# A change to a kernel

A Trainium2 kernel in Tile for eight cores. Each change is traced through the code before it is run; then its result is given, and at the end why.

## The inputs

From the reference program:

~~~python
D_MODEL = 1024
BATCH = 1
SEQ = 256
DEPTH = 1
D_MIX = D_MODEL
N_MIXERS = 4
GROUP_W = D_MIX // N_MIXERS
CONF_KERNEL = 31
CONF_GROUPS = 4
GN_EPS = 1e-5
SCONV_KERNEL = 3
ATT_HEADS = 4
HEAD_DIM = GROUP_W // ATT_HEADS
MOBA_BLOCK = 256
MOBA_TOP_K = 3
Q_BLOCK = 128
LRU_BLOCKS = 4
LRU_BLOCK_W = GROUP_W // LRU_BLOCKS
LRU_CONV = 4
LRU_C = 8.0
D_FF = 4 * D_MODEL
RMS_EPS = 1e-6
CONF_COLS = 2 * GROUP_W
SC_COLS = 3 * GROUP_W
ATT_COLS = 3 * GROUP_W
LRU_COLS = 2 * GROUP_W
IN_COLS = CONF_COLS + SC_COLS + ATT_COLS + LRU_COLS
kernel_name = "hybrid_parallel_groups_moba_rglru_conv"
_drawn_inputs = setup_float32
def setup_float32(seed: int = 0) -> dict:
    key = jax.random.key(0)
    ks = jax.random.split(key, 24)
    f32 = jnp.float32
    def nrm(k, shape, scale):
        return jax.random.normal(k, shape, f32) * scale
    def gain(k, shape):
        return 1.0 + 0.05 * jax.random.normal(k, shape, f32)
    u = jax.random.uniform(ks[20], (DEPTH, GROUP_W), f32, 0.9, 0.999)
    base = u ** (1.0 / LRU_C)
    lru_lam = jnp.log(base) - jnp.log1p(-base)
    return {
        "x": jax.random.normal(ks[0], (BATCH, SEQ, D_MODEL), f32),
        "pre_mix_g": gain(ks[1], (DEPTH, D_MODEL)),
        "w_in": nrm(ks[2], (DEPTH, D_MODEL, IN_COLS), D_MODEL ** -0.5),
        "conf_dw_w": nrm(ks[3], (DEPTH, CONF_KERNEL, GROUP_W), CONF_KERNEL ** -0.5),
        "conf_dw_b": nrm(ks[4], (DEPTH, GROUP_W), 0.02),
        "conf_gn_g": gain(ks[5], (DEPTH, GROUP_W)),
        "conf_gn_b": nrm(ks[6], (DEPTH, GROUP_W), 0.02),
        "sconv_w": nrm(ks[7], (DEPTH, SCONV_KERNEL, GROUP_W), SCONV_KERNEL ** -0.5),
        "lru_conv_w": nrm(ks[8], (DEPTH, LRU_CONV, GROUP_W), LRU_CONV ** -0.5),
        "lru_conv_b": nrm(ks[9], (DEPTH, GROUP_W), 0.02),
        "lru_wa": nrm(ks[10], (DEPTH, LRU_BLOCKS, LRU_BLOCK_W, LRU_BLOCK_W), LRU_BLOCK_W ** -0.5),
        "lru_ba": nrm(ks[11], (DEPTH, GROUP_W), 0.02),
        "lru_wx": nrm(ks[12], (DEPTH, LRU_BLOCKS, LRU_BLOCK_W, LRU_BLOCK_W), LRU_BLOCK_W ** -0.5),
        "lru_bx": nrm(ks[13], (DEPTH, GROUP_W), 0.02),
        "lru_lam": lru_lam,
        "w_out": nrm(ks[14], (DEPTH, D_MIX, D_MODEL), D_MIX ** -0.5),
        "post_mix_g": gain(ks[15], (DEPTH, D_MODEL)),
        "pre_mlp_g": gain(ks[16], (DEPTH, D_MODEL)),
        "mlp_w1": nrm(ks[17], (DEPTH, D_MODEL, D_FF), D_MODEL ** -0.5),
        "mlp_w2": nrm(ks[18], (DEPTH, D_FF, D_MODEL), D_FF ** -0.5),
        "post_mlp_g": gain(ks[19], (DEPTH, D_MODEL)),
    }
def setup_float32(seed=0):
    import zlib
    import numpy as np
    out = dict(_drawn_inputs(seed))
    spreads = {}
    factors = {'conf_dw_b': 3.614, 'conf_gn_b': 7.267, 'lru_ba': 59.076, 'lru_bx': 35.296}
    for name, (base, spread) in spreads.items():
        noise = np.random.default_rng([zlib.crc32(name.encode()), seed]).standard_normal(out[name].shape)
        drawn = base * np.exp(spread * noise) if base else spread * noise
        out[name] = __import__('jax').numpy.asarray(drawn.astype(out[name].dtype))
    for name, factor in factors.items():
        out[name] = (out[name] * factor).astype(out[name].dtype)
    return out
def setup_inputs():
    return {k: jnp.asarray(v).astype(jnp.bfloat16) for k, v in setup_float32(0).items()}
~~~

## The kernel

This version passes the check below.

~~~python
import concourse.bass as bass
from concourse import mybir
from concourse.libnrt import ArmIdentity
E = mybir.EngineType
AF = mybir.ActivationFunctionType
OP = mybir.AluOpType
AX = mybir.AxisListType
BF = mybir.dt.bfloat16
F32 = mybir.dt.float32
GROUPS = [list(range(8))]
_RANK = [ArmIdentity(k, n=128).logical % 8 for k in range(128)]
ALIKE = [x for x in range(1, 128) if all(_RANK[k] == _RANK[k ^ x] for k in range(128))]
ARM_ENGINES = [E.PE, E.DVE, E.Activation, E.Pool, E.SP]
NEG = -1.0e30
LN1P = [.9999964239, -.4998741238, .3317990258, -.2407338084, .1676540711, -.0953293897, .0360884937, -.0064535442]
def input_shard_spec():
    a8 = ("core_a", "core_b", "hbm")
    g4 = ("core_a", "core_b")
    vec = (None, g4)
    return {
        "w_in": (None, None, "hbm"),
        "conf_dw_w": (None, None, g4), "conf_dw_b": vec, "conf_gn_g": vec, "conf_gn_b": vec,
        "sconv_w": (None, None, g4), "lru_conv_w": (None, None, g4), "lru_conv_b": vec,
        "lru_wa": (None, g4, None, None), "lru_ba": vec, "lru_wx": (None, g4, None, None),
        "lru_bx": vec, "lru_lam": vec,
        "mlp_w1": (None, None, a8), "mlp_w2": (None, a8, None),
    }
def kernel(tc, ins, outs):
    nc = tc.nc
    V, S, P, T, SY = nc.vector, nc.scalar, nc.gpsimd, nc.tensor, nc.sync
    x = ins["x"][0]
    w_in = ins["w_in"][0]
    with tc.sbuf_pool(name="sb", bufs=1) as sb, tc.psum_pool(name="ps", bufs=1) as pp:
        def st(name, shape, dt=BF):
            return sb.tile(shape, dt, name=name)
        bank = [pp.tile([128, 512], F32, name=f"bank{i}") for i in range(8)]
        def pbf(i):
            return bank[i][:].bitcast(BF)
        xt = st("xt", [128, 2, 1024])
        wt = st("wt", [128, 8, 320])
        wo = st("wo", [128, 8, 1024])
        w1 = st("w1", [128, 8, 512])
        w2 = st("w2", [128, 4, 1024])
        hT = st("hT", [128, 8, 256])
        sqj = st("sqj", [128, 1024])
        sqk = st("sqk", [128, 1024])
        ident = st("ident", [128, 128])
        ones = st("ones", [128, 256])
        tri = st("tri", [128, 128])
        rows = st("rows", [8, 128])
        gcol = st("gcol", [128, 8], F32)
        ss = st("ss", [128, 2], F32)
        mhalf = st("mhalf", [128, 2], F32)
        ss2 = st("ss2", [128, 2], F32)
        rst = st("rst", [128, 2], F32)
        diag = st("diag", [128, 2, 128])
        rbc = st("rbc", [128, 256], F32)
        y = st("y", [128, 256])
        yr = st("yr", [128, 8, 32])
        xres = st("xres", [128, 256])
        xg = st("xg", [128, 256])
        gpm = st("gpm", [128, 256], F32)
        gpl = st("gpl", [128, 256], F32)
        gpo = st("gpo", [128, 256], F32)
        gp2 = st("gp2", [128, 256], F32)
        gall = st("gall", [4, 3, 256])
        gsel = st("gsel", [4, 128])
        msel = st("msel", [128, 32], F32)
        bsel = st("bsel", [128, 128])
        rsel = st("rsel", [128, 2, 32])
        epsn = st("epsn", [128, 1], F32)
        crow = st("crow", [64, 64])
        crov = st("crov", [8, 64])
        crol = st("crol", [8, 64])
        vcol = st("vcol", [128, 16], F32)
        lamc = st("lamc", [64, 1])
        ln_ = st("ln_", [64, 8], F32)
        ccol = st("ccol", [128, 64], F32)
        ctap = st("ctap", [128, 32])
        cmat = st("cmat", [128, 64])
        hsel = st("hsel", [128, 2])
        lconv = st("lconv", [128, 16, 64])
        sdiag = st("sdiag", [128, 3, 64])
        ua = st("ua", [128, 256])
        ub = st("ub", [128, 256])
        uc = st("uc", [128, 256])
        zb = st("zb", [128, 288])
        th = st("th", [128, 256])
        sq = st("sq", [128, 128])
        bc = st("bc", [128, 4], F32)
        gv = st("gv", [128, 2], F32)
        gr = st("gr", [128, 2], F32)
        f0 = st("f0", [128, 128], F32)
        f1 = st("f1", [128, 128], F32)
        f2 = st("f2", [128, 128], F32)
        f3 = st("f3", [128, 128], F32)
        f4 = st("f4", [128, 128], F32)
        f5 = st("f5", [128, 128], F32)
        h0 = st("h0", [128, 128], F32)
        hc = st("hc", [128, 1], F32)
        tr = st("tr", [128, 128])
        ti = st("ti", [128, 128])
        xc = st("xc", [128, 128])
        gs = st("gs", [128, 128])
        g1 = st("g1", [128, 128])
        g2 = st("g2", [128, 128])
        g3 = st("g3", [128, 128])
        gg = st("gg", [128, 128])
        wld = st("wld", [64, 2, 64])
        wab = st("wab", [128, 2, 128])
        qa = st("qa", [128, 256])
        ka = st("ka", [128, 256])
        pe_ = st("pexp", [128, 384])
        pt = st("ptT", [128, 384])
        vv = st("vv", [128, 2, 64])
        nm = st("nm", [128, 2], F32)
        sm = st("sm", [128, 2], F32)
        rsm = st("rsm", [128, 2], F32)
        sp = st("sp", [128, 4], F32)
        gate = st("gate", [128, 16])
        dmy = st("dmy", [128, 2], F32)
        def warm(n, w=256):
            for _ in range(n):
                T.matmul(bank[7][:, 0:w], lhsT=ones[:, 0:128], rhs=ones[:, 0:w], start=True, stop=True)
        with tc.manual_schedule(engines={E.PE, E.DVE, E.Activation, E.Pool, E.SP}):
            V.memset(ones[:], 1.0)
            V.memset(crow[:], 0.0)
            V.memset(crov[:], 0.0)
            V.memset(crol[:], 0.0)
            V.memset(dmy[:], 1.0)
            V.memset(epsn[:], 1e-6)
            V.memset(mhalf[:], -0.5)
            V.memset(zb[:], 0.0)
            SY.dma_start(out=xt[:, 0, :], in_=x[0:128, :])
            S.dma_start(out=xt[:, 1, :], in_=x[128:256, :])
            P.dma_start(out=rows[:], in_=ins["pre_mix_g"][0].rearrange("(k p) -> k p", p=128))
            S.dma_start(out=crow[0:31, :], in_=ins["conf_dw_w"][0])
            S.activation(dmy[:, 0:1], dmy[:, 0:1], AF.Exp)
            pid = SY.partition_id()
            wk = w_in.rearrange("(k p) f -> p k f", p=128)
            wtv = wt[:].rearrange("p k (i f) -> p k i f", i=5)
            base = (pid // 2) * 64
            first = base + (pid % 2) * 768
            second = base + (1 - pid % 2) * 768
            for i, off in enumerate((first, first + 256, second, second + 256, base + 512)):
                SY.dma_start(out=wtv[:, :, i], in_=wk[:, :, bass.ds(off, 64)])
            P.affine_select(out=ident[:], in_=ones[:, 0:128], pattern=[[-1, 128]], compare_op=OP.is_equal,
                            fill=0.0, base=0, channel_multiplier=1)
            P.dma_start(out=lamc[:], in_=ins["lru_lam"][0].unsqueeze(1))
            P.dma_start(out=crow[32:36, :], in_=ins["lru_conv_w"][0])
            for i, nme in enumerate(["lru_conv_b", "lru_ba", "lru_bx"]):
                P.dma_start(out=crol[i:i + 1, :], in_=ins[nme][:, :])
            P.dma_start(out=wld[:, 0, :], in_=ins["lru_wa"][0, 0])
            P.dma_start(out=wld[:, 1, :], in_=ins["lru_wx"][0, 0])
            for i, nme in enumerate(["conf_dw_b", "conf_gn_g", "conf_gn_b"]):
                SY.dma_start(out=crov[i:i + 1, :], in_=ins[nme][:, :])
            SY.dma_start(out=crov[4:7, :], in_=ins["sconv_w"][0])
            for i, nme in enumerate(["post_mix_g", "pre_mlp_g", "post_mlp_g"]):
                SY.dma_start(out=gall[:, i, :], in_=ins[nme][0].rearrange("(j f) -> j f", j=4))
            wov = ins["w_out"][0].rearrange("(s m g c) d -> s m g c d", s=2, m=2, g=4)
            for g_ in range(4):
                for s_ in range(2):
                    SY.dma_start(out=wo[0:64, 2 * g_ + s_, :], in_=wov[s_, 0, g_])
                    SY.dma_start(out=wo[64:128, 2 * g_ + s_, :], in_=wov[s_, 1, g_])
            for j in range(4):
                V.tensor_copy(gsel[:, 32 * j:32 * j + 32], ident[0:4, j:j + 1].to_broadcast([4, 32]))
            warm(12)
            T.transpose(pbf(5)[:, 0:8], rows[:], ident[0:8, 0:8])
            for aid in tc.SwitchCoreId([E.PE, E.DVE, E.Activation, E.Pool], n=128, alike=ALIKE):
                r = aid.logical % 8
                g, kind = r // 2, r % 2
                def vcols(src):
                    for hh in range(2):
                        T.transpose(pbf(6)[hh * 64:hh * 64 + 64, 512:520], src[:], ident[0:8, 0:8])
                    V.tensor_copy(vcol[:, 0:8], pbf(6)[:, 512:520])
                if kind == 0:
                    V.memset(cmat[:], -1.0 / 64)
                    V.memset(hsel[:], 0.0)
                    V.memset(ctap[:], 0.0)
                    V.memset(hsel[0:64, 0:1], 1.0 / 64)
                    V.memset(hsel[64:128, 1:2], 1.0 / 64)
                    V.tensor_tensor(cmat[0:64, :], cmat[0:64, :], ident[0:64, 0:64], op=OP.add)
                    V.tensor_tensor(cmat[64:128, :], cmat[64:128, :], ident[64:128, 64:128], op=OP.add)
                else:
                    V.memset(wab[:], 0.0)
                    S.activation(ln_[:, 0:1], lamc[:], AF.Abs)
                    S.activation(ln_[:, 1:2], ln_[:, 0:1], AF.Exp, scale=-1.0)
                    P.tensor_scalar(ln_[:, 2:3], ln_[:, 1:2], LN1P[7], LN1P[6], op0=OP.mult, op1=OP.add)
                    for a_ in LN1P[5::-1]:
                        P.tensor_scalar(ln_[:, 2:3], ln_[:, 2:3], ln_[:, 1:2], a_, op0=OP.mult, op1=OP.add)
                    P.tensor_scalar(ln_[:, 3:4], lamc[:], -1.0, 0.0, op0=OP.mult, op1=OP.max)
                for t in range(2):
                    V.scalar_tensor_tensor(sqk[:, 0:512], xt[:, t, 0:512], 1.0, xt[:, t, 0:512], op0=OP.mult, op1=OP.mult,
                                           accum_out=ss[:, t:t + 1])
                    S.activation(sqj[:, 0:512], xt[:, t, 512:1024], AF.Square, accum_out=ss2[:, t:t + 1])
                for t in range(2):
                    for k in range(8):
                        b, o = k // 4, (k % 4) * 256
                        T.transpose(pbf(b)[:, o + t * 128:o + t * 128 + 128], xt[:, t, k * 128:(k + 1) * 128], ident[:])
                V.tensor_tensor(ss[:], ss[:], ss2[:], op=OP.add)
                V.tensor_copy(gcol[:], pbf(5)[:, 0:8])
                V.tensor_scalar(rst[:], ss[:], 1.0 / 1024, 1e-6, op0=OP.mult, op1=OP.add)
                P.tensor_tensor(rst[:], rst[:], mhalf[:], op=OP.pow)
                for k in range(4):
                    V.tensor_scalar(hT[:, k, :], pbf(0)[:, k * 256:k * 256 + 256], gcol[:, k:k + 1], None, op0=OP.mult)
                    S.activation(hT[:, 4 + k, :], pbf(1)[:, k * 256:k * 256 + 256], AF.Copy, scale=gcol[:, 4 + k:5 + k])
                for hh in range(2):
                    T.transpose(pbf(6)[hh * 64:hh * 64 + 64, 0:64], crow[:], ident[0:64, 0:64])
                for j in range(4):
                    T.matmul(bank[7][32 * j:32 * j + 32, 256:512], lhsT=ident[:, 32 * (r % 4):32 * (r % 4) + 32],
                             rhs=xt[:, r // 4, 256 * j:256 * j + 256], start=True, stop=True, tile_position=(0, 32 * j))
                psA, psB, ps3 = bank[2][:, 0:256], bank[3][:, 0:256], bank[4][64:128, 0:256]
                if kind == 1:
                    vcols(crol)
                for k in (0, 4, 1, 5, 2, 6, 3, 7):
                    T.matmul(psA, lhsT=wt[:, k, 0:128], rhs=hT[:, k, :], start=k == 0, stop=k == 7)
                for t in range(2):
                    V.tensor_scalar(diag[:, t, :], ident[:], rst[:, t:t + 1], None, op0=OP.mult)
                for t in range(2):
                    T.matmul(bank[5][:, t * 128:t * 128 + 128], lhsT=ones[:, 0:128], rhs=diag[:, t, :], start=True, stop=True)
                V.tensor_copy(ccol[:], pbf(6)[:, 0:64])
                if kind == 1:
                    for hh in range(2):
                        q = slice(hh * 64, hh * 64 + 64)
                        V.tensor_copy(wab[q, :, q], wld[:])
                    V.tensor_scalar(bc[:, 0:2], vcol[:, 1:3], 0.5, None, op0=OP.mult)
                S.copy(rbc[:], bank[5][:, 0:256])
                if kind == 0:
                    V.tensor_scalar(ctap[0:64, 0:31], ccol[0:64, 0:31], 0.5, None, op0=OP.mult)
                    V.tensor_scalar(ctap[64:128, 0:30], ccol[64:128, 1:31], 0.5, None, op0=OP.mult)
                    tapv = ctap[:].rearrange("p (i two) -> p i two", two=2)
                    for hf in range(2):
                        P.tensor_tensor(lconv[:, 8 * hf:8 * hf + 8, :], cmat[:].unsqueeze(1).to_broadcast([128, 8, 64]),
                                        tapv[:, 8 * hf:8 * hf + 8, 0:1].to_broadcast([128, 8, 64]), op=OP.mult)
                    V.tensor_tensor(ua[:], psA, rbc[:], op=OP.mult)
                    S.activation(th[0:64, :], ua[64:128, :], AF.Tanh, scale=0.5)
                    for k in range(8):
                        T.matmul(psB, lhsT=wt[:, k, 128:256], rhs=hT[:, k, :], start=k == 0, stop=k == 7)
                    V.scalar_tensor_tensor(zb[0:64, 30:286], th[0:64, :], 1.0, ua[0:64, :], op0=OP.add, op1=OP.mult)
                    V.tensor_copy(zb[64:128, 29:285], zb[0:64, 30:286])
                    for k in range(4):
                        T.matmul(ps3, lhsT=wt[:, k, 256:320], rhs=hT[:, k, :], start=k == 0, stop=False)
                    vcols(crov)
                    V.tensor_copy(sq[0:64, 0:1], vcol[0:64, 0:1])
                    V.tensor_scalar(bc[:, 1:3], vcol[:, 1:3], 0.5, None, op0=OP.mult)
                    psc = bank[0][:, 0:128]
                    for hh in range(2):
                        T.matmul(bank[6][hh * 64:hh * 64 + 64, 300:301], lhsT=cmat[0:64, :], rhs=sq[0:64, 0:1],
                                 start=True, stop=True)
                    V.tensor_tensor(ub[64:128, :], psB[0:64, :], rbc[0:64, :], op=OP.mult)
                    V.tensor_tensor(uc[64:128, :], psB[64:128, :], rbc[64:128, :], op=OP.mult)
                    V.tensor_tensor(th[64:128, :], ub[64:128, :], uc[64:128, :], op=OP.mult)
                    for i in range(3):
                        V.tensor_scalar(sdiag[64:128, i, :], ident[64:128, 64:128], vcol[64:128, 4 + i:5 + i],
                                        None, op0=OP.mult)
                    V.tensor_copy(bc[:, 0:1], bank[6][:, 300:301])
                    for i in range(16):
                        for hh in range(2):
                            T.matmul(bank[0][hh * 64:hh * 64 + 64, 0:128], lhsT=lconv[:, i, :],
                                     rhs=zb[:, 2 * i + 128 * hh:2 * i + 128 * hh + 128], start=i == 0, stop=i == 15)
                    for k in range(4, 8):
                        T.matmul(ps3, lhsT=wt[:, k, 256:320], rhs=hT[:, k, :], start=False, stop=k == 7)
                    S.activation(sq[:], psc, AF.Square, bias=bc[:, 0:1])
                    S.activation(f1[:], psc, AF.Identity, bias=bc[:, 0:1])
                    T.matmul(bank[1][:, 0:2], lhsT=sq[:], rhs=hsel[:], start=True, stop=True)
                    V.tensor_scalar(gv[:], bank[1][:, 0:2], 1e-5, None, op0=OP.add)
                    P.tensor_tensor(gr[:], gv[:], mhalf[:], op=OP.pow)
                    pss = bank[6][64:128, 0:256]
                    T.matmul(pss, lhsT=sdiag[64:128, 2, :], rhs=th[64:128, :], start=True, stop=False)
                    T.matmul(bank[6][64:128, 1:256], lhsT=sdiag[64:128, 1, :], rhs=th[64:128, 0:255], start=False, stop=False)
                    T.matmul(bank[6][64:128, 2:256], lhsT=sdiag[64:128, 0, :], rhs=th[64:128, 0:254], start=False, stop=True)
                    V.tensor_tensor(ub[64:128, :], ps3, rbc[64:128, :], op=OP.mult)
                    V.tensor_scalar(diag[:, 0, :], ident[:], gr[:, 0:1], None, op0=OP.mult)
                    S.activation(diag[:, 1, :], ident[:], AF.Copy, scale=gr[:, 1:2])
                    for hh in range(2):
                        T.matmul(bank[5][hh * 64:hh * 64 + 64, 0:128], lhsT=ones[:, 0:64], rhs=diag[:, hh, :],
                                 start=True, stop=True)
                    V.tensor_tensor(y[64:128, :], pss, ub[64:128, :], op=OP.mult)
                    V.tensor_tensor(f2[:], f1[:], bank[5][:, 0:128], op=OP.mult)
                    S.activation(f3[:], f2[:], AF.Tanh, scale=bc[:, 1:2], bias=bc[:, 2:3])
                    V.tensor_scalar(f4[:], f2[:], bc[:, 1:2], bc[:, 2:3], op0=OP.mult, op1=OP.add)
                    for hh in range(2):
                        q = slice(hh * 64, hh * 64 + 64)
                        V.scalar_tensor_tensor(y[0:64, hh * 128:hh * 128 + 128], f3[q, :], 1.0, f4[q, :],
                                               op0=OP.add, op1=OP.mult)
                    S.activation(dmy[:, 1:2], dmy[:, 1:2], AF.Sqrt)
                else:
                    for i in range(2):
                        V.tensor_scalar(lconv[0:64, i, :], ident[0:64, 0:64], ccol[0:64, 32 + 2 * i:33 + 2 * i],
                                        None, op0=OP.mult)
                        V.tensor_scalar(lconv[64:128, i, :], ident[64:128, 64:128], ccol[64:128, 33 + 2 * i:34 + 2 * i],
                                        None, op0=OP.mult)
                    V.tensor_scalar(ln_[:, 4:5], ln_[:, 2:3], ln_[:, 1:2], ln_[:, 3:4], op0=OP.mult, op1=OP.add)
                    for hh in range(2):
                        q = slice(hh * 64, hh * 64 + 64)
                        V.tensor_scalar(sp[q, 0:1], ln_[:, 4:5], 4.0, None, op0=OP.mult)
                        V.tensor_scalar(sp[q, 1:2], ln_[:, 4:5], -4.0, None, op0=OP.mult)
                    P.memset(tri[:], 0.0)
                    P.affine_select(out=tri[:], in_=tri[:], pattern=[[-1, 128]], compare_op=OP.is_ge,
                                    fill=NEG, base=0, channel_multiplier=1)
                    P.memset(qa[64:65, :], 2.0 ** (-2.0 * (g + 1)))
                    P.iota(ka[64:65, :], pattern=[[1, 256]], base=0, channel_multiplier=0,
                           allow_small_or_imprecise_dtypes=True)
                    V.tensor_tensor(zb[0:64, 3:259], psA[0:64, :], rbc[0:64, :], op=OP.mult)
                    V.tensor_copy(zb[64:128, 2:258], zb[0:64, 3:259])
                    for hh in range(2):
                        V.tensor_tensor(gs[hh * 64:hh * 64 + 64, :], psA[64:128, hh * 128:hh * 128 + 128],
                                        rbc[64:128, hh * 128:hh * 128 + 128], op=OP.mult)
                    for k in range(4):
                        T.matmul(psB, lhsT=wt[:, k, 128:256], rhs=hT[:, k, :], start=k == 0, stop=k == 7)
                    for hh in range(2):
                        for i in range(2):
                            T.matmul(bank[6][hh * 64:hh * 64 + 64, 128:256], lhsT=lconv[:, i, :],
                                     rhs=zb[:, 2 * i + 128 * hh:2 * i + 128 * hh + 128], start=i == 0, stop=i == 1)
                    S.activation(xc[:], bank[6][:, 128:256], AF.Identity, bias=vcol[:, 0:1])
                    for k in range(4, 8):
                        T.matmul(psB, lhsT=wt[:, k, 128:256], rhs=hT[:, k, :], start=k == 0, stop=k == 7)
                    T.matmul(bank[7][:, 0:128], lhsT=wab[:, 0, :], rhs=xc[:], start=True, stop=True)
                    T.matmul(bank[5][:, 256:384], lhsT=wab[:, 1, :], rhs=xc[:], start=True, stop=True)
                    S.activation(tr[:], bank[7][:, 0:128], AF.Tanh, scale=0.5, bias=bc[:, 0:1])
                    S.activation(f0[:], tr[:], AF.Exp, scale=sp[:, 1:2], bias=sp[:, 1:2])
                    S.activation(f1[:], tr[:], AF.Tanh, scale=sp[:, 0:1], bias=sp[:, 0:1])
                    S.activation(ti[:], bank[5][:, 256:384], AF.Tanh, scale=0.5, bias=bc[:, 1:2])
                    P.tensor_tensor(g1[:], gs[:], gs[:], op=OP.mult)
                    P.tensor_scalar(g1[:], g1[:], 0.044715, 1.0, op0=OP.mult, op1=OP.add)
                    P.tensor_tensor(g2[:], g1[:], gs[:], op=OP.mult)
                    V.scalar_tensor_tensor(qa[0:64, :], psB[0:64, :], 0.125, rbc[0:64, :], op0=OP.mult, op1=OP.mult)
                    V.tensor_tensor(ka[0:64, :], psB[64:128, :], rbc[64:128, :], op=OP.mult)
                    s0, s1 = bank[0][:, 0:128], bank[1][:, 0:256]
                    T.matmul(s0, lhsT=qa[0:65, 0:128], rhs=ka[0:65, 0:128], start=True, stop=False)
                    T.matmul(s1, lhsT=qa[0:65, 128:256], rhs=ka[0:65, :], start=True, stop=False)
                    T.matmul(s0, lhsT=ident[:], rhs=tri[:], start=False, stop=True)
                    T.matmul(bank[1][:, 128:256], lhsT=ident[:], rhs=tri[:], start=False, stop=True)
                    for t in range(2):
                        for k in range(8):
                            T.matmul(bank[4][:, t * 64:t * 64 + 64], lhsT=hT[:, k, t * 128:t * 128 + 128],
                                     rhs=wt[:, k, 256:320], start=k == 0, stop=k == 7)
                    V.scalar_tensor_tensor(f5[:], ti[:], 1.0, xc[:], op0=OP.add, op1=OP.mult)
                    V.tensor_reduce(nm[:, 0:1], s0, axis=AX.X, op=OP.max, negate=True)
                    V.tensor_reduce(nm[:, 1:2], s1, axis=AX.X, op=OP.max, negate=True)
                    V.tensor_tensor(f2[:], f0[:], f0[:], op=OP.mult)
                    V.scalar_tensor_tensor(f3[:], f2[:], 1.0, f1[:], op0=OP.add, op1=OP.mult)
                    S.activation(g3[:], g2[:], AF.Tanh, scale=0.7978845608028654)
                    S.activation(pe_[:, 0:128], s0, AF.Exp, bias=nm[:, 0:1], accum_out=sm[:, 0:1])
                    S.activation(pe_[:, 128:384], s1, AF.Exp, bias=nm[:, 1:2], accum_out=sm[:, 1:2])
                    S.activation(f4[:], f3[:], AF.Sqrt, scale=0.25)
                    for t in range(2):
                        V.tensor_scalar(vv[:, t, :], bank[4][:, t * 64:t * 64 + 64], rst[:, t:t + 1], None, op0=OP.mult)
                    V.reciprocal(rsm[:], sm[:])
                    V.tensor_scalar(pe_[:, 0:128], pe_[:, 0:128], rsm[:, 0:1], None, op0=OP.mult)
                    V.tensor_scalar(pe_[:, 128:384], pe_[:, 128:384], rsm[:, 1:2], None, op0=OP.mult)
                    for t in range(3):
                        T.transpose(pbf(2)[:, t * 128:t * 128 + 128], pe_[:, t * 128:t * 128 + 128], ident[:])
                    V.scalar_tensor_tensor(gg[:], g3[:], 1.0, gs[:], op0=OP.add, op1=OP.mult)
                    V.tensor_copy(pt[:], pbf(2)[:, 0:384])
                    pso = bank[3][0:64, 0:256]
                    T.matmul(pso, lhsT=vv[:, 0, :], rhs=pt[:, 0:256], start=True, stop=False)
                    T.matmul(bank[3][0:64, 128:256], lhsT=vv[:, 1, :], rhs=pt[:, 256:384], start=False, stop=True)
                    V.tensor_tensor(f2[:], f4[:], f5[:], op=OP.mult)
                    V.tensor_tensor_scan(h0[0:64, :], f0[0:64, :], f2[0:64, :], 0.0, op0=OP.mult, op1=OP.add)
                    V.tensor_copy(hc[64:128, :], h0[0:64, 127:128])
                    V.tensor_tensor_scan(h0[64:128, :], f0[64:128, :], f2[64:128, :], hc[64:128, :], op0=OP.mult, op1=OP.add)
                    S.copy(y[0:64, :], pso)
                    for hh in range(2):
                        q = slice(hh * 64, hh * 64 + 64)
                        V.scalar_tensor_tensor(y[64:128, hh * 128:hh * 128 + 128], h0[q, :], 0.5, gg[q, :],
                                               op0=OP.mult, op1=OP.mult)
            with tc.collective(replica_groups=GROUPS, shared_outs=[yr[:]], sems=1) as cc:
                (s1_,) = cc.sems
                inc = cc.remote_dma_broadcast_einops(yr[:], y[:], remote_sem=s1_, rearrange="R p (S t) -> S p R t")
                cc.wait_inc(s1_, inc, acquire=[yr[:]])
            w1v = ins["mlp_w1"][0].rearrange("(k p) f -> p k f", p=128)
            w2v = ins["mlp_w2"][0].rearrange("(k p) f -> p k f", p=128)
            SY.dma_start(out=gate[:, 0:8], in_=y[:, 248:256])
            for k in (0, 2, 4, 6, 1, 3, 5, 7):
                SY.dma_start(out=w1[:, k, :], in_=w1v[:, k, :])
            for k in range(2):
                SY.dma_start(out=w2[:, k, :], in_=w2v[:, k, :])
            S.copy(xres[:], bank[7][:, 256:512])
            for i, dst in enumerate([gpm, gpl, gpo]):
                T.matmul(bank[1 + i][:, 0:256], lhsT=gsel[:], rhs=gall[:, i, :], start=True, stop=True)
                S.copy(dst[:], bank[1 + i][:, 0:256])
            V.tensor_tensor(gp2[:], gpm[:], gpl[:], op=OP.mult)
            V.tensor_reduce(msel[:], ident[:].rearrange("p (a q) -> p q a", q=32), axis=AX.X, op=OP.add)
            V.tensor_scalar(bsel[:].rearrange("p (a q) -> p a q", q=32), msel[:].unsqueeze(1).to_broadcast([128, 4, 32]),
                            1.0 / 1024, None, op0=OP.mult)
            V.tensor_tensor(xg[:], xres[:], gpl[:], op=OP.mult)
            psy = bank[0][:, 0:256]
            warm(5)
            for k in range(8):
                for j in range(4):
                    T.matmul(bank[0][32 * j:32 * j + 32, 0:256], lhsT=yr[:, k, :], rhs=wo[:, k, 256 * j:256 * j + 256],
                             start=k == 0, stop=k == 7, tile_position=(0, 32 * j))
            n1 = st("n1", [128, 4])
            n2 = st("n2", [128, 4], F32)
            junk = st("junk", [128, 256])
            junk2 = st("junk2", [128, 256])
            x2 = st("x2", [128, 256], F32)
            yg = st("yg", [128, 256], F32)
            yg2 = st("yg2", [128, 256], F32)
            h2 = st("h2", [128, 256])
            h2T = st("h2T", [128, 2, 128])
            ag = [st(f"ag{c}", [128, 8, 128]) for c in range(2)]
            rl = st("rl", [128, 4, 256])
            aT = st("aT", [128, 4, 256])
            part = st("part", [128, 2, 1024])
            red = [st(f"red{t}", [128, n]) for t, n in enumerate((1024, 512, 512))]
            zg = st("zg", [128, 256], F32)
            ov = st("ov", [128, 256])
            oall = st("oall", [128, 8, 256])
            with nc.allow_low_precision(reason="quarter sums in bf16"):
                S.activation(junk[:], psy, AF.Square, accum_out=n1[:, 0:1])
            V.tensor_tensor(yg2[:], psy, gp2[:], op=OP.mult)
            warm(2)
            T.matmul(bank[1][:, 0:1], lhsT=bsel[:], rhs=n1[:, 0:1], start=True, stop=True)
            warm(6)
            S.activation(n2[:, 0:1], bank[1][:, 0:1], AF.Sqrt, bias=epsn[:])
            V.reciprocal(n2[:, 0:1], n2[:, 0:1])
            V.scalar_tensor_tensor(h2[:], yg2[:], n2[:, 0:1], xg[:], op0=OP.mult, op1=OP.add)
            for c in range(2):
                T.transpose(pbf(3 - c)[:, 0:128], h2[:, c * 128:c * 128 + 128], ident[:])
                if c == 0:
                    V.tensor_copy(h2T[:, c, :], pbf(3 - c)[:, 0:128])
                else:
                    S.copy(h2T[:, c, :], pbf(3 - c)[:, 0:128])
            with tc.collective(replica_groups=GROUPS, shared_outs=[ag[0][:], ag[1][:]], sems=2) as cc:
                incs = [cc.remote_dma_broadcast_einops(ag[c][:], h2T[:, c, :], remote_sem=cc.sems[c],
                                                       repeat="R p f -> S p R f") for c in range(2)]
                for c in range(2):
                    cc.wait_inc(cc.sems[c], incs[c], acquire=[ag[c][:]])
            SY.dma_start(out=gate[:, 8:16], in_=h2T[:, 1, 120:128])
            for k in range(2, 4):
                SY.dma_start(out=w2[:, k, :], in_=w2v[:, k, :])
            V.memset(rsel[:], 0.0)
            with nc.allow_low_precision(reason="sums of a single one"):
                for t in range(2):
                    V.tensor_reduce(rsel[:, t, 16 * t:16 * t + 16], ident[:].rearrange("p (a q) -> p q a", q=16),
                                    axis=AX.X, op=OP.add)
            V.tensor_tensor(yg[:], psy, gpm[:], op=OP.mult)
            V.scalar_tensor_tensor(x2[:], yg[:], n2[:, 0:1], xres[:], op0=OP.mult, op1=OP.add)
            with nc.allow_low_precision(reason="quarter sums in bf16"):
                S.activation(junk2[:], x2[:], AF.Square, accum_out=n1[:, 1:2])
            warm(14)
            for c in range(2):
                for m in range(4):
                    for j in range(4):
                        T.matmul(bank[4 + m][:, 0:256] if m < 3 else bank[3][:, 0:256],
                                 lhsT=w1[:, 2 * j + c, m * 128:m * 128 + 128],
                                 rhs=ag[c][:].rearrange("p s (j t q) -> p j t s q", j=4, t=2)[:, j],
                                 start=c == 0 and j == 0, stop=c == 1 and j == 3)
                    if c == 1:
                        pm = bank[4 + m][:, 0:256] if m < 3 else bank[3][:, 0:256]
                        S.activation(rl[:, m, :], pm, AF.Relu)
                        V.tensor_tensor(aT[:, m, :], rl[:, m, :], rl[:, m, :], op=OP.mult)
            T.matmul(bank[7][:, 300:301], lhsT=bsel[:], rhs=n1[:, 1:2], start=True, stop=True)
            V.tensor_scalar(n2[:, 1:2], bank[7][:, 300:301], 1e-6, None, op0=OP.add)
            V.scalar_tensor_tensor(n2[:, 2:3], n2[:, 1:2], 1e-6, n2[:, 1:2], op0=OP.mult, op1=OP.mult)
            with tc.collective(replica_groups=GROUPS, shared_outs=[red[0][:], red[1][:], red[2][:]], sems=3) as cc:
                incs = []
                for t, n, b in ((0, 0, 0), (0, 1, 1), (1, 0, 4), (1, 1, 5)):
                    if t == 0 and n == 0:
                        for m in range(4):
                            for n_ in range(2):
                                T.matmul(bank[n_][:], lhsT=aT[:, m, 0:128], rhs=w2[:, m, n_ * 512:n_ * 512 + 512],
                                         start=m == 0, stop=m == 3)
                    elif t == 1:
                        for m in range(4):
                            T.matmul(bank[b][:], lhsT=aT[:, m, 128:256], rhs=w2[:, m, n * 512:n * 512 + 512],
                                     start=m == 0, stop=m == 3)
                    if n == 0:
                        V.tensor_copy(part[:, t, 0:512], bank[b][:])
                    else:
                        S.copy(part[:, t, 512:1024], bank[b][:])
                    if (t, n) == (0, 1):
                        incs.append(cc.remote_dma_broadcast_einops(red[0][:], part[:, 0, :], remote_sem=cc.sems[0],
                                                                   rearrange="R (S p) c -> S (R p) c"))
                    elif t == 1:
                        incs.append(cc.remote_dma_broadcast_einops(red[1 + n][:], part[:, 1, n * 512:n * 512 + 512],
                                                                   remote_sem=cc.sems[1 + n],
                                                                   rearrange="R (S p) c -> S (R p) c"))
                for i in range(3):
                    cc.wait_inc(cc.sems[i], incs[i], acquire=[red[i][:]])
            for i, (t, js) in enumerate(((0, (0, 1, 2, 3)), (1, (0, 1)), (1, (2, 3)))):
                for j in js:
                    T.matmul(bank[6][32 * j:32 * j + 32, 0:256], lhsT=rsel[:, t, :],
                             rhs=red[i][:, 256 * (j - js[0]):256 * (j - js[0]) + 256],
                             start=t == 0, stop=t == 1, tile_position=(0, 32 * j))
            psz = bank[6][:, 0:256]
            with nc.allow_low_precision(reason="quarter sums in bf16"):
                S.activation(junk[:], psz, AF.Square, accum_out=n1[:, 2:3])
            V.tensor_tensor(zg[:], psz, gpo[:], op=OP.mult)
            T.matmul(bank[2][:, 0:1], lhsT=bsel[:], rhs=n1[:, 2:3], start=True, stop=True)
            S.activation(n2[:, 3:4], bank[2][:, 0:1], AF.Sqrt, bias=n2[:, 2:3])
            V.reciprocal(n2[:, 3:4], n2[:, 3:4])
            V.scalar_tensor_tensor(ov[:], zg[:], n2[:, 3:4], x2[:], op0=OP.mult, op1=OP.add)
            with tc.collective(replica_groups=GROUPS, shared_outs=[oall[:]], sems=1) as cc:
                (s4_,) = cc.sems
                inc = cc.remote_dma_broadcast_einops(oall[:], ov[:], remote_sem=s4_, repeat="R p f -> S p R f")
                cc.wait_inc(s4_, inc, acquire=[oall[:]])
            out = outs[0][0].rearrange("(r t) (j f) -> j t r f", r=8, j=4)
            for j in range(4):
                (SY if j % 2 == 0 else S).dma_start(out=out[j], in_=oall[32 * j:32 * j + 32])
~~~

## The check

Each version is built for the chip and then run in the instruction-level simulator with its race detector on. The run must end, and the outputs must be finite and agree with the reference within bounds. A version can fail by a data race, a semaphore race, a deadlock, NaN or inf, wrong values, a read of memory that it has not written, or a refusal by the build. The simulator fills memory that was never written with NaN and refuses most reads of bytes that still belong to an earlier tile. Tile gives a tile its slot at its first write; tiles of one tag take their slots in the order in which the code first writes them, while other ready work may be reordered; a deadlock over slots is found when the kernel is built.

## Change 1, to the kernel above

~~~diff
--- before.py
+++ after.py
@@ -150,8 +150,8 @@
             P.dma_start(out=crow[32:36, :], in_=ins["lru_conv_w"][0])
             for i, nme in enumerate(["lru_conv_b", "lru_ba", "lru_bx"]):
                 P.dma_start(out=crol[i:i + 1, :], in_=ins[nme][:, :])
-            P.dma_start(out=wld[:, 0, :], in_=ins["lru_wa"][0, 0])
-            P.dma_start(out=wld[:, 1, :], in_=ins["lru_wx"][0, 0])
+            SY.dma_start(out=wld[:, 0, :], in_=ins["lru_wa"][0, 0])
+            SY.dma_start(out=wld[:, 1, :], in_=ins["lru_wx"][0, 0])
             for i, nme in enumerate(["conf_dw_b", "conf_gn_g", "conf_gn_b"]):
                 SY.dma_start(out=crov[i:i + 1, :], in_=ins[nme][:, :])
             SY.dma_start(out=crov[4:7, :], in_=ins["sconv_w"][0])
@@ -165,7 +165,6 @@
             for j in range(4):
                 V.tensor_copy(gsel[:, 32 * j:32 * j + 32], ident[0:4, j:j + 1].to_broadcast([4, 32]))
             warm(12)
-            T.transpose(pbf(5)[:, 0:8], rows[:], ident[0:8, 0:8])
             for aid in tc.SwitchCoreId([E.PE, E.DVE, E.Activation, E.Pool], n=128, alike=ALIKE):
                 r = aid.logical % 8
                 g, kind = r // 2, r % 2
@@ -183,47 +182,48 @@
                     V.tensor_tensor(cmat[64:128, :], cmat[64:128, :], ident[64:128, 64:128], op=OP.add)
                 else:
                     V.memset(wab[:], 0.0)
-                    S.activation(ln_[:, 0:1], lamc[:], AF.Abs)
-                    S.activation(ln_[:, 1:2], ln_[:, 0:1], AF.Exp, scale=-1.0)
-                    P.tensor_scalar(ln_[:, 2:3], ln_[:, 1:2], LN1P[7], LN1P[6], op0=OP.mult, op1=OP.add)
-                    for a_ in LN1P[5::-1]:
-                        P.tensor_scalar(ln_[:, 2:3], ln_[:, 2:3], ln_[:, 1:2], a_, op0=OP.mult, op1=OP.add)
-                    P.tensor_scalar(ln_[:, 3:4], lamc[:], -1.0, 0.0, op0=OP.mult, op1=OP.max)
                 for t in range(2):
                     V.scalar_tensor_tensor(sqk[:, 0:512], xt[:, t, 0:512], 1.0, xt[:, t, 0:512], op0=OP.mult, op1=OP.mult,
                                            accum_out=ss[:, t:t + 1])
                     S.activation(sqj[:, 0:512], xt[:, t, 512:1024], AF.Square, accum_out=ss2[:, t:t + 1])
                 for t in range(2):
-                    for k in range(8):
+                    if t == 1:
+                        T.transpose(pbf(5)[:, 0:8], rows[:], ident[0:8, 0:8])
+                    for k in (0, 4, 1, 5, 2, 6, 3, 7):
                         b, o = k // 4, (k % 4) * 256
                         T.transpose(pbf(b)[:, o + t * 128:o + t * 128 + 128], xt[:, t, k * 128:(k + 1) * 128], ident[:])
                 V.tensor_tensor(ss[:], ss[:], ss2[:], op=OP.add)
                 V.tensor_copy(gcol[:], pbf(5)[:, 0:8])
                 V.tensor_scalar(rst[:], ss[:], 1.0 / 1024, 1e-6, op0=OP.mult, op1=OP.add)
                 P.tensor_tensor(rst[:], rst[:], mhalf[:], op=OP.pow)
+                if kind == 1:
+                    P.tensor_scalar(ln_[:, 2:3], ln_[:, 1:2], LN1P[7], LN1P[6], op0=OP.mult, op1=OP.add)
+                    for a_ in LN1P[5::-1]:
+                        P.tensor_scalar(ln_[:, 2:3], ln_[:, 2:3], ln_[:, 1:2], a_, op0=OP.mult, op1=OP.add)
+                    P.tensor_scalar(ln_[:, 3:4], lamc[:], -1.0, 0.0, op0=OP.mult, op1=OP.max)
                 for k in range(4):
                     V.tensor_scalar(hT[:, k, :], pbf(0)[:, k * 256:k * 256 + 256], gcol[:, k:k + 1], None, op0=OP.mult)
                     S.activation(hT[:, 4 + k, :], pbf(1)[:, k * 256:k * 256 + 256], AF.Copy, scale=gcol[:, 4 + k:5 + k])
                 for hh in range(2):
                     T.transpose(pbf(6)[hh * 64:hh * 64 + 64, 0:64], crow[:], ident[0:64, 0:64])
+                if kind == 1:
+                    S.activation(ln_[:, 0:1], lamc[:], AF.Abs)
+                    S.activation(ln_[:, 1:2], ln_[:, 0:1], AF.Exp, scale=-1.0)
                 for j in range(4):
                     T.matmul(bank[7][32 * j:32 * j + 32, 256:512], lhsT=ident[:, 32 * (r % 4):32 * (r % 4) + 32],
                              rhs=xt[:, r // 4, 256 * j:256 * j + 256], start=True, stop=True, tile_position=(0, 32 * j))
                 psA, psB, ps3 = bank[2][:, 0:256], bank[3][:, 0:256], bank[4][64:128, 0:256]
+                for t in range(2):
+                    V.tensor_scalar(diag[:, t, :], ident[:], rst[:, t:t + 1], None, op0=OP.mult)
+                V.tensor_copy(ccol[:], pbf(6)[:, 0:64])
+                for i, k in enumerate((0, 4, 1, 5, 2, 6, 3, 7)):
+                    T.matmul(psA, lhsT=wt[:, k, 0:128], rhs=hT[:, k, :], start=i == 0, stop=i == 7)
+                    if i == 5:
+                        for t in range(2):
+                            T.matmul(bank[5][:, t * 128:t * 128 + 128], lhsT=ones[:, 0:128], rhs=diag[:, t, :],
+                                     start=True, stop=True)
                 if kind == 1:
                     vcols(crol)
-                for k in (0, 4, 1, 5, 2, 6, 3, 7):
-                    T.matmul(psA, lhsT=wt[:, k, 0:128], rhs=hT[:, k, :], start=k == 0, stop=k == 7)
-                for t in range(2):
-                    V.tensor_scalar(diag[:, t, :], ident[:], rst[:, t:t + 1], None, op0=OP.mult)
-                for t in range(2):
-                    T.matmul(bank[5][:, t * 128:t * 128 + 128], lhsT=ones[:, 0:128], rhs=diag[:, t, :], start=True, stop=True)
-                V.tensor_copy(ccol[:], pbf(6)[:, 0:64])
-                if kind == 1:
-                    for hh in range(2):
-                        q = slice(hh * 64, hh * 64 + 64)
-                        V.tensor_copy(wab[q, :, q], wld[:])
-                    V.tensor_scalar(bc[:, 0:2], vcol[:, 1:3], 0.5, None, op0=OP.mult)
                 S.copy(rbc[:], bank[5][:, 0:256])
                 if kind == 0:
                     V.tensor_scalar(ctap[0:64, 0:31], ccol[0:64, 0:31], 0.5, None, op0=OP.mult)
@@ -290,11 +290,6 @@
                                         None, op0=OP.mult)
                         V.tensor_scalar(lconv[64:128, i, :], ident[64:128, 64:128], ccol[64:128, 33 + 2 * i:34 + 2 * i],
                                         None, op0=OP.mult)
-                    V.tensor_scalar(ln_[:, 4:5], ln_[:, 2:3], ln_[:, 1:2], ln_[:, 3:4], op0=OP.mult, op1=OP.add)
-                    for hh in range(2):
-                        q = slice(hh * 64, hh * 64 + 64)
-                        V.tensor_scalar(sp[q, 0:1], ln_[:, 4:5], 4.0, None, op0=OP.mult)
-                        V.tensor_scalar(sp[q, 1:2], ln_[:, 4:5], -4.0, None, op0=OP.mult)
                     P.memset(tri[:], 0.0)
                     P.affine_select(out=tri[:], in_=tri[:], pattern=[[-1, 128]], compare_op=OP.is_ge,
                                     fill=NEG, base=0, channel_multiplier=1)
@@ -304,6 +299,10 @@
                     V.tensor_tensor(zb[0:64, 3:259], psA[0:64, :], rbc[0:64, :], op=OP.mult)
                     V.tensor_copy(zb[64:128, 2:258], zb[0:64, 3:259])
                     for hh in range(2):
+                        q = slice(hh * 64, hh * 64 + 64)
+                        V.tensor_copy(wab[q, :, q], wld[:])
+                    V.tensor_scalar(bc[:, 0:2], vcol[:, 1:3], 0.5, None, op0=OP.mult)
+                    for hh in range(2):
                         V.tensor_tensor(gs[hh * 64:hh * 64 + 64, :], psA[64:128, hh * 128:hh * 128 + 128],
                                         rbc[64:128, hh * 128:hh * 128 + 128], op=OP.mult)
                     for k in range(4):
@@ -316,16 +315,21 @@
                     for k in range(4, 8):
                         T.matmul(psB, lhsT=wt[:, k, 128:256], rhs=hT[:, k, :], start=k == 0, stop=k == 7)
                     T.matmul(bank[7][:, 0:128], lhsT=wab[:, 0, :], rhs=xc[:], start=True, stop=True)
-                    T.matmul(bank[5][:, 256:384], lhsT=wab[:, 1, :], rhs=xc[:], start=True, stop=True)
+                    T.matmul(bank[7][:, 128:256], lhsT=wab[:, 1, :], rhs=xc[:], start=True, stop=True)
+                    V.scalar_tensor_tensor(qa[0:64, :], psB[0:64, :], 0.125, rbc[0:64, :], op0=OP.mult, op1=OP.mult)
+                    V.tensor_tensor(ka[0:64, :], psB[64:128, :], rbc[64:128, :], op=OP.mult)
+                    V.tensor_scalar(ln_[:, 4:5], ln_[:, 2:3], ln_[:, 1:2], ln_[:, 3:4], op0=OP.mult, op1=OP.add)
+                    for hh in range(2):
+                        q = slice(hh * 64, hh * 64 + 64)
+                        V.tensor_scalar(sp[q, 0:1], ln_[:, 4:5], 4.0, None, op0=OP.mult)
                     S.activation(tr[:], bank[7][:, 0:128], AF.Tanh, scale=0.5, bias=bc[:, 0:1])
-                    S.activation(f0[:], tr[:], AF.Exp, scale=sp[:, 1:2], bias=sp[:, 1:2])
-                    S.activation(f1[:], tr[:], AF.Tanh, scale=sp[:, 0:1], bias=sp[:, 0:1])
-                    S.activation(ti[:], bank[5][:, 256:384], AF.Tanh, scale=0.5, bias=bc[:, 1:2])
+                    S.activation(ti[:], bank[7][:, 128:256], AF.Tanh, scale=0.5, bias=bc[:, 1:2])
+                    V.tensor_scalar(h0[:], tr[:], 1.0, sp[:, 0:1], op0=OP.add, op1=OP.mult)
+                    S.activation(f1[:], h0[:], AF.Tanh)
+                    S.activation(f0[:], h0[:], AF.Exp, scale=-1.0)
                     P.tensor_tensor(g1[:], gs[:], gs[:], op=OP.mult)
                     P.tensor_scalar(g1[:], g1[:], 0.044715, 1.0, op0=OP.mult, op1=OP.add)
                     P.tensor_tensor(g2[:], g1[:], gs[:], op=OP.mult)
-                    V.scalar_tensor_tensor(qa[0:64, :], psB[0:64, :], 0.125, rbc[0:64, :], op0=OP.mult, op1=OP.mult)
-                    V.tensor_tensor(ka[0:64, :], psB[64:128, :], rbc[64:128, :], op=OP.mult)
                     s0, s1 = bank[0][:, 0:128], bank[1][:, 0:256]
                     T.matmul(s0, lhsT=qa[0:65, 0:128], rhs=ka[0:65, 0:128], start=True, stop=False)
                     T.matmul(s1, lhsT=qa[0:65, 128:256], rhs=ka[0:65, :], start=True, stop=False)
~~~

### Trace

1. The hunks in order.
 - a. The two `wld` loads move from `P` to `SY`; they touch `wld` [64,2,64].
 - b. `T.transpose(pbf(5)[:, 0:8], rows[:], ...)` leaves its place after `warm(12)`.
 - c. The six-statement `ln_` block leaves the head of the kind 1 branch. The `rows` transpose reappears before the t == 1 transposes, and k runs 0,4,1,5,2,6,3,7. The `P` part of the `ln_` block lands after the `pow` on `rst`. The two `S.activation` lines land after the `crow` transposes.
 - d. The `diag` scalings, the `ccol` copy and the broadcast matmuls into bank 5 are reordered around the psA loop, which now uses `start=i == 0, stop=i == 7`. `vcols(crol)` follows it.
 - e. `wab` and `bc` are filled later; `ln_[:, 4:5]` and `sp` later still.
 - f. The second gate product goes to `bank[7][:, 128:256]` instead of `bank[5][:, 256:384]`. `qa` and `ka` are formed earlier. `h0` takes `(tr + 1) * sp0`, and `f1`, `f0` read it.

2. Hunk a. `wld` is read by `V.tensor_copy(wab[q, :, q], wld[:])`. It stays a plain bf16 load, which the Trainium skill's DMA page allows from the sync queue; no cast or accumulate is involved. The copy reads a tile whose two halves are traced as written before it, so Tile places the wait. Closed.

3. Hunk b/c, the `rows` transpose. Does `gcol` still see it? `V.tensor_copy(gcol[:], pbf(5)[:, 0:8])` follows both t trips, and the transpose is issued at t == 1, once, before it. The writer of `rows` is the early `P.dma_start(out=rows[:], ...)`. Bank 5 is next written by the i == 5 matmuls, traced after the `gcol` copy, so that overwrite waits. Changing the k order alters only issue order: k = 0 goes to bank 0 offset 0, k = 4 to bank 1 offset 0, k = 7 to bank 1 offset 768. Each destination is written once per t, as before. Closed.

4. Hunk c, the `ln_` block. For kind 1 the statements as now written come in this order:
 - `P.tensor_scalar(ln_[:, 2:3], ln_[:, 1:2], LN1P[7], LN1P[6], ...)`
 - six trips of `P.tensor_scalar(ln_[:, 2:3], ln_[:, 2:3], ln_[:, 1:2], a_, ...)`, a_ from `LN1P[5]` down to `LN1P[0]`
 - `P.tensor_scalar(ln_[:, 3:4], lamc[:], ...)`
 - the `hT` lines and the `crow` transposes
 - `S.activation(ln_[:, 0:1], lamc[:], AF.Abs)`
 - `S.activation(ln_[:, 1:2], ln_[:, 0:1], AF.Exp, scale=-1.0)`.
 Who writes column 1 of `ln_` before the first Pool line reads it? The starting memsets cover `ones`, `crow`, `crov`, `crol`, `dmy`, `epsn`, `mhalf` and `zb`; `ln_` is not among them. No DMA names it. In the kind 0 branch nothing writes it. The only writer of column 1 is the Exp, which now stands below.

5. Could the builder nevertheless place Exp first, since the two run on different engines? Dependencies are recorded per instruction as the code is traced, from the tile's access history. When the Pool read is traced there is no earlier write of column 1, so there is no read-after-write edge to make. When Exp is traced, the earlier Pool reads stand in the history, so Exp gets a write-after-read edge on them. The enforced order is thus Pool first, Exp after: the opposite of the data flow. `tc.manual_schedule` lists Pool and Activation among its engines, and nothing in it turns a later write into an earlier one.

6. Is there a second pass through which an older value could be present? The arms are traced for several cores, but a core runs only its own arm, and that arm executes once. A write traced in another kind 1 arm is not executed by this core. So on cores 1, 3, 5 and 7 column 1 is bare memory at the first Pool `tensor_scalar`. Finding: a read of never-written SBUF, on every schedule.

7. What would follow from it. With the NaN fill, `ln_[:, 2:3]` is NaN after the first Horner step, then `ln_[:, 4:5]`, `sp`, `h0`, `f0`, `f1`, and through `y` and the broadcast every core. The read itself comes first.

8. Does it make a race as well? The Exp write is ordered behind the Pool reads by the edge in step 5, and the later `V` read of `ln_[:, 2:3]`, `[:, 1:2]` and `[:, 3:4]` follows all three writers in the text. No unordered pair is seen, nor a cycle: the Pool reads wait for nothing from Activation's later lines.

9. Hunk d. The psA sum: trip i = 0 is k = 0 with start, i = 3 is k = 5, i = 7 is k = 7 with stop. Each k is used once. The two bank 5 matmuls at i == 5 start groups in another bank. The Trainium skill's PSUM page says `first_mm` clears bits over the bank containing the output only, so the open bank 2 group is untouched. `diag` is scaled before the loop from `rst`, after the `pow`. `ccol` is copied from bank 6 bf16 0:64 before `vcols(crol)` writes bf16 512:520, in fp32 columns 256 to 259; disjoint and ordered. Closed.

10. Hunk e. `wab` is zeroed at the branch head and its diagonal blocks are copied before the bank 7 products read it. `vcol[:, 1:3]` is filled by `vcols(crol)` before `bc[:, 0:2]`. `sp[:, 0:1]` is written on both 64-partition halves before `h0`; `sp[:, 1:2]` has no reader left. Closed.

11. Hunk f, bank 7. Columns 256:512 hold the x selection that `S.copy(xres[:], bank[7][:, 256:512])` reads later. The two products write 0:128 and 128:256 with start and stop, which clears bits and not data, so those columns survive. Both are complete single-matmul groups, so the second start spoils no open sum. Closed.

12. Hunk f, algebra. Formerly `f0 = exp(-4L*tr - 4L)` and `f1 = tanh(4L*tr + 4L)`. Now `h0 = (tr + 1)*4L`, `f1 = tanh(h0)`, `f0 = exp(-h0)`: the same values. `h0` is later overwritten by the scan, traced after both reads. `qa` and `ka` read bank 3 after the k = 7 stop. Closed.

13. Weighing. The bank 5, 6 and 7 moves and the new decay formula hold. The `ln_` reorder does not: the Pool polynomial consumes column 1 before Exp has produced it, and the recorded edge makes that certain. The forecast is a stop at the read of never-written memory in the first Pool `tensor_scalar` on `ln_`; a report as NaN on the way is the nearest alternative, since the fill spreads at once.

Verdict before the run: it reads memory that it has not written, or goes out of bounds (chance of passing: 3 in 100).

### Result

The version read memory that it had not written, or went out of bounds.

~~~text
concourse.bass_interp.WorkerFailure: Worker process crashed during simulation: 2 (exit code 1), 4 (exit code 1), 6 (exit code 1), 8 (exit code 1)
Worker 2 raised RuntimeError: Attempt to read data for sbuf tensor ln__146 (id: 44) accessed memory that's uninitialized
(The other workers' errors are in this exception's `raised`, and on stderr.)
~~~

## Trying a fix

Step 4 found it: `ln__146` is `ln_`, and workers 2, 4, 6 and 8 are likely the four kind 1 cores. The repair must write column 1 first; moving the Pool lines below Exp keeps Activation's late placement and Pool's order.

~~~diff
--- before.py
+++ after.py
@@ -197,9 +197,4 @@
                 V.tensor_scalar(rst[:], ss[:], 1.0 / 1024, 1e-6, op0=OP.mult, op1=OP.add)
                 P.tensor_tensor(rst[:], rst[:], mhalf[:], op=OP.pow)
-                if kind == 1:
-                    P.tensor_scalar(ln_[:, 2:3], ln_[:, 1:2], LN1P[7], LN1P[6], op0=OP.mult, op1=OP.add)
-                    for a_ in LN1P[5::-1]:
-                        P.tensor_scalar(ln_[:, 2:3], ln_[:, 2:3], ln_[:, 1:2], a_, op0=OP.mult, op1=OP.add)
-                    P.tensor_scalar(ln_[:, 3:4], lamc[:], -1.0, 0.0, op0=OP.mult, op1=OP.max)
                 for k in range(4):
                     V.tensor_scalar(hT[:, k, :], pbf(0)[:, k * 256:k * 256 + 256], gcol[:, k:k + 1], None, op0=OP.mult)
@@ -210,4 +205,8 @@
                     S.activation(ln_[:, 0:1], lamc[:], AF.Abs)
                     S.activation(ln_[:, 1:2], ln_[:, 0:1], AF.Exp, scale=-1.0)
+                    P.tensor_scalar(ln_[:, 2:3], ln_[:, 1:2], LN1P[7], LN1P[6], op0=OP.mult, op1=OP.add)
+                    for a_ in LN1P[5::-1]:
+                        P.tensor_scalar(ln_[:, 2:3], ln_[:, 2:3], ln_[:, 1:2], a_, op0=OP.mult, op1=OP.add)
+                    P.tensor_scalar(ln_[:, 3:4], lamc[:], -1.0, 0.0, op0=OP.mult, op1=OP.max)
                 for j in range(4):
                     T.matmul(bank[7][32 * j:32 * j + 32, 256:512], lhsT=ident[:, 32 * (r % 4):32 * (r % 4) + 32],
~~~

The Pool polynomial now follows Exp in the text, so its read of column 1 waits for that write. Pool still has `pow` before it and `tri` after it. The Exp waits for nothing that Pool does later, so no cycle arises. No tile, bank or count changes. The remaining risk is a fault in the other moves that the first stop hid; the bank 5, 6 and 7 accesses and the new decay formula hold when followed through the code. Chance of passing: 94 in 100.

The patched version passed the check.

The pass confirms the order: with the Pool lines below `AF.Exp`, column 1 is written before it is read, and no second fault showed. The patch cures the fault; the patched version was not run on a chip. It gives up the polynomial's place right after `pow`. Raising the two `S.activation` lines above the Pool block is another place to mend; that was not tested.

## Why change 1 failed

The code's order decides the case: Tile tracks dependencies between accesses as they are traced, so a read traced first cannot wait for a later write; the later write can only be held behind the read. Before the change the `AF.Abs` and `AF.Exp` lines stood above the Pool lines in one block; change 1 put them below. On a chip (not run) the polynomial would take whatever bytes SBUF held, so the decay coefficients would depend on those bytes.

The trace in hindsight. The forecast was right. Steps 4 and 5 decided it, and both hold. The recounts hold: six Horner trips from `LN1P[5::-1]`; psA indices i = 0, 3, 7 giving k = 0, 5, 7; bf16 512:520 being fp32 columns 256 to 259. Step 7's spread of NaN was not reached, since the read itself stopped the run. The patched version keeps the moves examined in steps 2, 3 and 9 to 12 and passed, which settles them for the checker only. Step 8's account of ordering is not contradicted by the message.

To carry over. When a block that produces and consumes a tile is split and moved, on one engine or several, check for each part of the tile that its writer still precedes its first reader in the code, because Tile orders accesses as traced.
